# A change to a kernel

A Trainium2 kernel in raw Bass. Each change is traced through the code before it is run; then its result is given, and at the end why.

## The inputs

From the reference program:

~~~python
D_MODEL = 1024
BATCH = 1
SEQ = 512
DEPTH = 1
EPS = 1e-6
CONV_CH = 512
CONV_K = 31
N_HEADS = 8
HEAD_DIM = 64
ATT_W = N_HEADS * HEAD_DIM
N_IDX_HEADS = 4
IDX_DIM = 64
TOPK_MAX = 256
Q_BLOCK = 128
NUM_BUCKETS = 32
MAX_DISTANCE = 128
SSM_HEADS = 8
SSM_HEAD_DIM = 64
SSM_INNER = SSM_HEADS * SSM_HEAD_DIM
SSM_GROUPS = 2
SSM_STATE = 128
SSM_CONV_K = 4
SSM_XBC = SSM_INNER + 2 * SSM_GROUPS * SSM_STATE
CHUNK = 128
D_MIX = CONV_CH + ATT_W + SSM_INNER
COL_SIZES = [CONV_CH, CONV_CH,
             ATT_W, ATT_W, ATT_W,
             N_IDX_HEADS * IDX_DIM, IDX_DIM, N_IDX_HEADS,
             SSM_INNER, SSM_XBC, SSM_HEADS]
SPLITS = [int(v) for v in np.cumsum(COL_SIZES)[:-1]]
D_IN = int(sum(COL_SIZES))
D_FF = 2816
FFN_CONV_K = 3
kernel_name = "hybrid_conv_dsa_ssd_block"
_drawn_inputs = setup_inputs
def setup_inputs(seed: int = 0) -> dict:
    key = jax.random.key(seed)
    ks = jax.random.split(key, 24)
    f32 = jnp.float32
    nrm = lambda k, shape, scale: jax.random.normal(k, shape, f32) * scale
    gain = lambda k, shape: 1.0 + 0.05 * jax.random.normal(k, shape, f32)
    dt0 = jnp.exp(jax.random.uniform(ks[14], (DEPTH, SSM_HEADS), f32, math.log(1e-3), math.log(1e-1)))
    return {
        "x": jax.random.normal(ks[0], (BATCH, SEQ, D_MODEL), f32),
        "rel_bias": nrm(ks[1], (NUM_BUCKETS, N_HEADS), 0.1),
        "norm_mix_g": gain(ks[2], (DEPTH, D_MODEL)),
        "w_in": nrm(ks[3], (DEPTH, D_MODEL, D_IN), D_MODEL ** -0.5),
        "conv_dw_w": nrm(ks[4], (DEPTH, CONV_K, CONV_CH), CONV_K ** -0.5),
        "conv_dw_b": nrm(ks[5], (DEPTH, CONV_CH), 0.02),
        "conv_ln_g": gain(ks[6], (DEPTH, CONV_CH)),
        "conv_ln_b": nrm(ks[7], (DEPTH, CONV_CH), 0.02),
        "q_norm_g": gain(ks[8], (DEPTH, HEAD_DIM)),
        "k_norm_g": gain(ks[9], (DEPTH, HEAD_DIM)),
        "ssm_conv_w": nrm(ks[10], (DEPTH, SSM_CONV_K, SSM_XBC), SSM_CONV_K ** -0.5),
        "ssm_conv_b": nrm(ks[11], (DEPTH, SSM_XBC), 0.02),
        "dt_bias": dt0 + jnp.log(-jnp.expm1(-dt0)),
        "a_log": jnp.log(jax.random.uniform(ks[12], (DEPTH, SSM_HEADS), f32, 1.0, 16.0)),
        "d_skip": gain(ks[13], (DEPTH, SSM_HEADS)),
        "ssm_norm_g": gain(ks[15], (DEPTH, SSM_INNER)),
        "w_out": nrm(ks[16], (DEPTH, D_MIX, D_MODEL), D_MIX ** -0.5),
        "norm_ffn_g": gain(ks[17], (DEPTH, D_MODEL)),
        "w_up": nrm(ks[18], (DEPTH, D_MODEL, 2 * D_FF), D_MODEL ** -0.5),
        "ffn_conv_w": nrm(ks[19], (DEPTH, FFN_CONV_K, 2 * D_FF), FFN_CONV_K ** -0.5),
        "ffn_conv_b": nrm(ks[20], (DEPTH, 2 * D_FF), 0.02),
        "w_down": nrm(ks[21], (DEPTH, D_FF, D_MODEL), D_FF ** -0.5),
    }
def setup_inputs(seed=0):
    import zlib
    import numpy as np
    out = dict(_drawn_inputs(seed))
    spreads = {}
    factors = {'rel_bias': 7.377,
     'conv_dw_b': 4.379,
     'conv_ln_g': 2.891,
     'conv_ln_b': 8.0,
     'q_norm_g': 8.0,
     'k_norm_g': 8.0,
     'ssm_conv_b': 3.871,
     'd_skip': 4.747,
     'ffn_conv_b': 4.471}
    for name, (base, spread) in spreads.items():
        noise = np.random.default_rng([zlib.crc32(name.encode()), seed]).standard_normal(out[name].shape)
        drawn = base * np.exp(spread * noise) if base else spread * noise
        out[name] = __import__('jax').numpy.asarray(drawn.astype(out[name].dtype))
    for name, factor in factors.items():
        out[name] = (out[name] * factor).astype(out[name].dtype)
    return out
~~~

## The kernel

This version passes the check below. Parts that the changes do not touch are left out, as marked.

~~~python
from contextlib import ExitStack
import numpy as np
import concourse.bass as bass
from concourse import mybir
ALU = mybir.AluOpType
ACT = mybir.ActivationFunctionType
AX_X = mybir.AxisListType.X
F32 = mybir.dt.float32
F32R = mybir.dt.float32r
BF16 = mybir.dt.bfloat16
P = 128
SEQ, DM = 512, 1024
NT = SEQ // P
KD = DM // P
EPS = 1e-6
CONV_CH, CONV_K = 512, 31
NH, HD = 8, 64
NPAIR = NH // 2
NIH, ID = 4, 64
TOPK = 128
NBUCKET, MAXDIST = 32, 128
SH, SP_, SG, SK = 8, 64, 2, 4
D_FF, FK = 2816, 3
NF = D_FF // P
COLS = np.cumsum([0, CONV_CH, CONV_CH, 512, 512, 512, NIH * ID, ID, NIH, 512, 1024, SH])
C_CA, C_CG, C_Q, C_K, C_V, C_IQ, C_IK, C_IW, C_Z, C_XBC, C_DT = [int(v) for v in COLS[:-1]]
MASKED = -3.0e38
TAKEN = -3.3e38
NG = 640
R_CB, R_LG, R_LB, R_SW, R_SB, R_FB = 0, 4, 8, 12, 44, 52
R_QG, R_KG = 96, 97
N_ROW0 = 98
R_CW = N_ROW0
R_FW = R_CW + CONV_K * 4
N_PRM = R_FW + FK * 2 * NF
MIX_TILE = {"att": 4, "conv": 0, "ssm": 8}
CHUNKS = [("iq", 0)]
for what in "qkv":
    CHUNKS += [(what, 0), (what, 1)]
CHUNKS += [("conv", j) for j in range(4)] + [("xbc", j) for j in range(4)] + [("z", 0), ("z", 1)]
CHUNKS += [("out", (g, half)) for g in MIX_TILE for half in range(2)]
UP0 = len(CHUNKS)
CHUNKS += [("up", j) for j in range(NF)]
DN0 = len(CHUNKS)
CHUNKS += [("down", j) for j in range(NF // 2)]
NSLOT = 2
UNIT_AT = [2 * u for u in range(16)]
BF_CONSTS = 3
def bucket_onehot():
    n = np.maximum(511 - np.arange(NG), 0)
    nf = np.maximum(n, 1).astype(np.float32)
    half = NBUCKET // 2
    large = half + (np.log(nf / np.float32(half)) / np.float32(np.log(MAXDIST / half))
                    * np.float32(NBUCKET - half)).astype(np.int32)
    b = np.where(n < half, n, np.minimum(large, NBUCKET - 1))
    return (np.arange(NBUCKET)[:, None] == b[None, :]).astype(np.float32)
TOP_SLOTS = (9, 34)
DW_SLOTS = (38, 49, 69)
SSD_SLOTS = (67, 71, 76, 80)
DW_POOL = 1
POOL_COLS = 640
POOL_LO = [c for c in range(UP0) if CHUNKS[c] not in (("k", 1), ("v", 1))]
def turn_banks(b):
    return 1 if 2 * P * (b + 1) <= 512 else 2
def make_plan():
    slots = [[("mg", n // 4, n % 4)] for n in range(4 * UP0)]
    front = [[] for _ in slots]
    def put(n, *steps):
        slots[n] += steps
    fill = [[] for _ in slots]
    for c in range(1, UP0 + 1):
        fill[4 * c - 4].append(("hi", c))
        fill[4 * c - 3].append(("lo", c))
    def spread(steps, a, b):
        for i, st_ in enumerate(steps):
            fill[a + i * (b - a + 1) // len(steps)].append(st_)
    at = {c: 4 * n for n, c in enumerate(CHUNKS[:UP0])}
    put(2, ("ev", "iq", 0))
    put(3, ("small",), ("ev", "ik", 0), ("ev", "iq", 1))
    put(4, ("iwT",), ("dt", 0))
    put(6, ("dt", 1))
    put(8, ("dt", 2))
    for n, b in ((5, 1), (6, 2), (8, 3)):
        put(n, *[("idx", b, h) for h in range(NIH)])
    rounds = [(k, b, r) for r in range(TOPK // 8) for k in ("topmax", "topmark") for b in (1, 2, 3)]
    spread(rounds, *TOP_SLOTS)
    put(TOP_SLOTS[1] + 1, *[("sel", b) for b in (1, 2, 3)])
    put(1, ("gtab",))
    for h in range(NH):
        put(11 + h, ("tbias", h))
    for w, what in enumerate("qk"):
        n = at[(what, 1)]
        for t in range(NT):
            put(n + 1 + t, ("qkev", what, t))
        fill[n + 4].append(("qkms", what))
        front[n + 7].append(("qkn", what))
        put(n + 8, ("qkT", what, 0), ("qkT", what, 1))
        put(n + 9, ("qkT", what, 2), ("qkT", what, 3))
    for t in range(NT):
        put(at[("v", 1)] + 1 + t, ("ev", "v", t))
    a0 = at[("v", 1)] + 4
    for u in range(NT * NPAIR):
        b, hp = divmod(u, NPAIR)
        n = a0 + UNIT_AT[u]
        put(n, ("score", u, b, hp))
        front[n + 1].append(("logit", u, b, hp))
        front[n + 2].append(("share", u))
        for e in range(turn_banks(b)):
            put(n + 2 + e, ("turn", u, b, hp, e))
            front[n + 3 + e].append(("evT", u, b, e))
        n += 2 + turn_banks(b)
        put(n, ("pv", u, b, hp))
        if hp == NPAIR - 1:
            front[n + 1].append(("attout", b))
    for j in range(4):
        n = at[("conv", j)]
        put(n + 2, ("ev", "cg", j))
        put(n + 4, ("ev", "ca", j))
    for n in (1, 3):
        fill[at[("conv", n)] + 5] += [("glu", n - 1), ("glu", n)]
    d0, d1, d2 = DW_SLOTS
    spread([("dw", 0, i) for i in range(CONV_K)], d0, d1)
    spread([("dwp", DW_POOL, i) for i in range(1, CONV_K)], d0, d2 - 5)
    spread([("dw", DW_POOL, i) for i in range(CONV_K)], d0 + 1, d2 - 4)
    spread([("dw", j, i) for i in range(CONV_K) for j in (2, 3)], d1 + 1, d2)
    for t in range(NT):
        put(d2 + 1 + t // 2, ("ln", t))
        front[d2 + 2 + t // 2].append(("lnn", t))
    for j in range(4):
        put(d2 + 4 + j // 2, ("lnT", j))
    for m in range(8):
        n = at[("xbc", 0)] + 2 * m + 2
        put(n, ("xbase", m))
        put(n + 1, *[("xtap", m, i) for i in range(1, SK)])
    s0 = at[("z", 0)] + 2
    put(s0, ("silux",), ("cs",))
    put(s0 + 1, *[("xt", t) for t in range(NT)])
    for t in range(NT):
        put(at[("z", 1)] + 1 + t, ("ev", "z", t))
    put(at[("z", 1)] + 5, ("siluz",))
    for t, n in enumerate(SSD_SLOTS):
        put(n, ("csr", t))
        front[n + 1].append(("seg", t))
        put(n + 1, ("ssd", t))
        front[n + 2].append(("sct", t))
        put(n + 2, ("yd", t))
        front[n + 3].append(("ssdout", t))
        put(n + 3, ("ysq", t))
        put(n + 4, ("yms", t))
        front[n + 5].append(("yn", t))
        put(n + 5, ("yT", t))
        front[n + 6].append(("ssdT", t))
    for t in range(NT):
        put(at[("out", ("ssm", 0))] + 2 + t, ("sq2", t, 0))
    for c in range(at[("out", ("att", 0))], 4 * UP0 - 1):
        (g, half), t = CHUNKS[c // 4][1], c % 4
        put(c + 1, ("wo", g, half, t))
    last = 4 * UP0 - 1
    for t in range(NT - 1):
        put(last - 3 + t + 1, ("sq2", t, 1))
        if t < NT - 2:
            front[last - 3 + t + 2].append(("norm2", t))
            put(last - 3 + t + 2, ("h2", t))
            if t < NT - 3:
                put(last - 3 + t + 3, ("h2ev", t))
    return [step for parts in zip(front, slots, fill) for part in parts for step in part] + [
        ("wo", "ssm", 1, NT - 1), ("sq2", NT - 1, 1), ("norm2", NT - 2), ("h2", NT - 2),
        ("h2ev", NT - 3), ("norm2", NT - 1), ("h2", NT - 1), ("h2ev", NT - 2), ("h2ev", NT - 1)]
PLAN = [("norm", t) for t in range(NT)] + [("hi", 0), ("lo", 0)]
PLAN += [("wsplit",), ("prm",)] + make_plan()
def make_groups():
    acc, aux, out, step = [], [], [], {}
    n = n_out = 0
    def group(*key):
        nonlocal n
        acc.append(key)
        n += 1
        step[key] = n
    for s in PLAN:
        k = s[0]
        if k in ("prm", "tbias", "idx", "ln", "lnT", "qkT", "cs", "iwT", "yT"):
            aux.append(s)
        elif k == "score":
            aux += [("score", s[1], e) for e in range(2)]
        elif k == "turn":
            aux.append(("turn", s[1], s[4]))
        elif k in ("norm", "h2"):
# ... lines 188 to 240 left out
HIGH = []
# ... lines 242 to 244 left out
    elif s[0] in ("attout", "ssdT"):
# ... lines 246 to 249 left out
FFN_BANK = [(len(ACC) + i) % 4 for i in range(4)]
ROUND0 = [(len(ACC) + i) // 4 for i in range(4)]
RING = {}
for ring, groups, first, count in (("acc", ACC, 0, 4), ("aux", AUX, 4, 3), ("out", OUT, 7, 1)):
    for n, g in enumerate(groups):
        RING[g] = (ring, n, first + n % count, n // count)
DOWN_BANK = [7, 4, 5, 6] + FFN_BANK
DRAINS = [(len(ACC) + 3 - b) // 4 for b in range(4)]
DRAINS += [sum(RING[g][2] == b for g in AUX) for b in (4, 5, 6)] + [len(OUT)]
def build(nc, x, rel_bias, norm_mix_g, w_in, conv_dw_w, conv_dw_b, conv_ln_g, conv_ln_b, q_norm_g,
# ... lines 260 to 263 left out
    gdram = nc.dram_tensor("distance_table", (NH, NG), F32, kind="Internal").ap()
    with ExitStack() as ctx:
        base = (nc.sbuf_base + 63) // 64 * 64
        top = [base]
        def at(name, shape, dt, offset=None):
            size = (int(np.prod(shape[1:])) * (2 if dt == BF16 else 4) + 31) // 32 * 32
            if offset is None:
                offset = top[0]
                top[0] += size
            return nc.alloc_sbuf_tensor_at(name, shape, dt, offset=offset)
        def region(kb):
            o = top[0]
            top[0] += int(kb * 1024)
            return o
        K = 1024
# ... lines 279 to 284 left out
        prm = at("prm", [P, N_PRM], F32)
        st = at("stats", [P, 832], F32)
        wraw = at("w_raw", [P, NSLOT, 2048], F32)
        whi = at("w_hi", [P, NSLOT, 2048], F32R)
        wlo = at("w_lo", [P, NSLOT, 2048], F32R)
        hhi = at("h_hi", [P, KD, SEQ], F32R)
        hlo = at("h_lo", [P, KD, SEQ], F32R)
        r2 = region(16)
        mix0 = top[0]
        r1, r3, r4, r5, r6, r7, rs = (region(kb) for kb in (16, 16, 16, 10.5, 16, 16, 8))
        x_sb = at("x_in", [P, NT, DM], F32, r2)
        xn = at("x_normed", [P, NT, DM], F32, r6)
        rows = at("param_rows", [P, 4, P], F32, rs)
        gm_row = at("gm_row", [P, DM], F32, r3)
        ws_raw = at("small_raw", [P, KD, ID + 12], F32, r4)
        ws_hi = at("small_hi", [P, KD, ID + 12], F32R, r4 + 4608)
        ws_lo = at("small_lo", [P, KD, ID + 12], F32R, r4 + 9216)
        oneh = at("onehot_sb", [NBUCKET, NG], F32, r7)
        relb = at("relb", [NBUCKET, NH], F32, r7 + 2560)
        gsb = at("gsb", [NH, NG], F32, r7 + 3 * K)
        jrev = at("jrev", [P, P], F32, r7 + 6 * K)
        trev = at("trev", [P, NH, 512], F32, r6)
        tbias = at("tbias", [P, NH, 512], F32, r2)
        iqT = at("iqT", [P, 2, SEQ], F32, r3)
        ikT = at("ikT", [P, SEQ], F32, r3 + 4 * K)
        iwT = at("iwdtT", [P, SEQ], F32, rs + 2 * K)
        relu = at("relu", [P, 2, 512], F32, r3 + 6 * K)
        rank = at("rank", [P, 3, 512], F32, r3 + 10 * K)
        selm = at("sel_mask", [P, 256 + 384 + 512], BF16, r5 + 8 * K)
        ident_b = at("ident_bf", [P, P], BF16, r5 + 8 * K + 2304)
        sqs = at("sq", [P, 2, 512], F32, rs + 4 * K)
        neg_l = at("neg_l", [P, P], F32, r1)
# ... lines 317 to 357 left out
        MIX = {"att": (att_hi, att_lo), "conv": (conv_hi, conv_lo), "ssm": (ssm_hi, ssm_lo)}
        free = [0]
        def col(n):
            free[0] += n
            return st[:, free[0] - n:free[0]]
# ... lines 363 to 380 left out
        bank = [ctx.enter_context(nc.psum_tensor(f"bank{b}", [P, 512], F32)) for b in range(8)]
        def sem(name):
            return ctx.enter_context(nc.semaphore(name))
# ... lines 384 to 391 left out
        w_hi_ready, w_lo_ready = sem("w_hi_ready"), sem("w_lo_ready")
        pool_lo_ready = sem("pool_lo_ready")
        ws_hi_ready, ws_lo_ready = sem("ws_hi_ready"), sem("ws_lo_ready")
        acc_step, aux_done, out_done = sem("acc_step"), sem("aux_done"), sem("out_done")
        drained = [sem(f"drained{b}") for b in range(8)]
        dve_step, act_step, pool_step = sem("dve_step"), sem("act_step"), sem("pool_step")
        hi_evac = sem("hi_evac")
# ... lines 399 to 428 left out
        def ps(*key):
            return bank[RING[key][2]]
        def finished(eng, *key):
            ring, n = RING[key][:2]
            if ring in ("acc", "out"):
                eng.wait_ge(acc_step if ring == "acc" else out_done, STEP[key])
            else:
                eng.wait_ge(aux_done, n + 1)
        def evacuated(eng, *key):
            eng.wait_ge(drained[RING[key][2]], RING[key][3] + 1)
        def drain(ins, *key):
            ins.then_inc(drained[RING[key][2]], 1)
        def claim(eng, *key):
            if RING[key][3]:
                eng.wait_ge(drained[RING[key][2]], RING[key][3])
# ... lines 444 to 456 left out
        def part_lo(eng, c, ready):
            cols = slice(0, POOL_COLS) if ready is pool_lo_ready else \
                slice(POOL_COLS if c in POOL_LO else 0, 2048)
            eng.wait_ge(w_hi_ready, c + 1)
            slot = c % NSLOT
            eng.tensor_tensor(wlo[:, slot, cols], wraw[:, slot, cols],
                              whi[:, slot, cols].bitcast(F32), ALU.subtract).then_inc(ready, 1)
        @block.sync
        def _(sp):
            def load(c):
                what, i = CHUNKS[c]
                if c >= NSLOT:
                    sp.wait_ge(w_lo_ready, c - NSLOT + 1)
                    if c - NSLOT in POOL_LO:
                        sp.wait_ge(pool_lo_ready, POOL_LO.index(c - NSLOT) + 1)
                slot = wraw[:, c % NSLOT, :]
                done = w_landed[c % NSLOT]
# ... lines 474 to 501 left out
            def put_rows(r, v):
                sp.dma_start(rows[r % P:r % P + v.shape[0], r // P, :], v).then_inc(s_rows, 16)
            def vec(v):
                return v.rearrange("o (r c) -> (o r) c", c=P)
# ... lines 506 to 509 left out
            for c0, n, at_ in ((C_IK, ID, 0), (C_IW, NIH, ID), (C_DT, SH, ID + NIH)):
                sp.dma_start(ws_raw[:, :, at_:at_ + n], wsrc[:, :, c0:c0 + n]).then_inc(s_small, 16)
            sp.dma_start(oneh[:, :], onehot).then_inc(s_oneh, 16)
            sp.dma_start(relb[:, :], rel_bias).then_inc(s_oneh, 16)
            load(1)
            for w, v in enumerate((dt_bias, a_log, d_skip)):
# ... lines 516 to 531 left out
            for s in PLAN:
                if s[0] == "lo" and s[1] + NSLOT < UP0 + 2:
                    load(s[1] + NSLOT)
                elif s[0] == "gtab":
                    evacuated(sp, "gt", 0)
                    evacuated(sp, "gt", 1)
                    sp.dma_start(gdram, gsb[:, :]).then_inc(s_gout, 16)
                    sp.wait_ge(s_gout, 16)
                    finished(sp, "hT", NT - 1, 1)
# ... lines 541 to 550 left out
            with sp.Fori(0, NF // 2 - 1) as n:
                for s in range(2):
                    c = UP0 + 2 + s
                    sp.wait_ge(w_lo_ready, n * 2 + (c - NSLOT + 1))
                    dst = wraw[:, c % NSLOT, :].rearrange("p (k s n) -> p k s n", k=KD, s=2)
                    for v, c0 in enumerate((D_FF, 0)):
# ... lines 557 to 568 left out
        def _(pool):
            n_link = [0]
            def link(ins):
                n_link[0] += 1
                ins.then_inc(pool_step, 1)
                pool.wait_ge(pool_step, n_link[0])
# ... lines 575 to 583 left out
            link(pool.affine_select(out=neg_q[:, :], in_=neg_l[:, :], compare_op=ALU.is_ge,
                                    fill=MASKED, base=0, pattern=[[-1, P]], channel_multiplier=1))
            link(pool.affine_select(out=neg_l[:, :], in_=neg_l[:, :], compare_op=ALU.is_ge,
                                    fill=MASKED, base=0, pattern=[[1, P]], channel_multiplier=-1))
            pool.affine_select(out=jrev[:, :], in_=jrev[:, :], compare_op=ALU.not_equal, fill=1.0,
                               base=-(P - 1), pattern=[[1, P]], channel_multiplier=1)\
                .then_inc(s_const, 1)
            def inverse_root(out_, in_, ready):
                n = out_.free_size()
                pool.tensor_tensor(out_, in_, half_neg[:, 0:n], ALU.pow).then_inc(ready, 1)
            for s in PLAN:
                k = s[0]
                if k == "norm":
                    t = s[1]
                    pool.wait_ge(ms_ready, t + 1)
                    inverse_root(rstd[:, t:t + 1], ssq[:, t:t + 1], rstd_ready)
                elif k == "qkms":
                    which = "qk".index(s[1])
                    pool.wait_ge(qkms_ready, which + 1)
                    inverse_root(rqk[:, 32 * which:32 * which + 32],
                                 ssqk[:, 32 * which:32 * which + 32], rqk_ready)
                elif k == "dw" and s[1] == DW_POOL:
                    _, j, i = s
                    if i == 0:
# ... lines 608 to 615 left out
                elif k == "seg":
                    t = s[1]
                    if t == 0:
# ... lines 619 to 623 left out
                        pool.wait_ge(ecs_ready, 1)
                        pool.wait_ge(dw_taps[DW_POOL], CONV_K)
                    else:
                        finished(pool, "yd", t - 1)
# ... lines 628 to 632 left out
                    def per_head(ap):
                        return ap.unsqueeze(2).to_broadcast([P, SH, SP_])
# ... lines 635 to 652 left out
        def _(act):
            n_link = [0]
            def link(ins):
                n_link[0] += 1
                ins.then_inc(act_step, 1)
                act.wait_ge(act_step, n_link[0])
            def high(out_, in_):
                act.activation(out_, in_, ACT.Copy).then_inc(hi_evac, 1)
            def take(dst, *key):
                finished(act, *key)
                drain(act.activation(dst, ps(*key)[:, :], ACT.Copy), *key)
            def split_hi(c):
                act.wait_ge(w_landed[c % NSLOT], 32 * (c // NSLOT + 1))
                if c >= NSLOT:
                    act.wait_ge(acc_step, STEP[("chunk", c - NSLOT)])
                act.activation(whi[:, c % NSLOT, :], wraw[:, c % NSLOT, :], ACT.Copy)\
                    .then_inc(w_hi_ready, 1)
            act.dma_start(gm_row[:, :], norm_mix_g.to_broadcast([P, DM])).then_inc(s_gm, 16)
            act.wait_ge(s_const, 1)
            act.activation(warm[:, 0:1], half_neg[:, 0:1], ACT.Square)
            def norm_hi(dst, key, t):
                for g in range(2):
                    finished(act, key, t, g)
                    high(dst[:, 4 * g:4 * g + 4, P * t:P * t + P],
                         ps(key, t, g)[:, :].rearrange("p (k q) -> p k q", k=4))
            for s in PLAN:
                k = s[0]
                if k == "prm":
                    finished(act, "prm")
                    drain(act.activation(prm[:, :], ps("prm")[:, 0:N_PRM], ACT.Copy), "prm")
                elif k == "gtab":
                    for i in range(2):
                        finished(act, "gt", i)
                        n = 512 if i == 0 else NG - 512
                        drain(act.activation(gsb[:, 512 * i:512 * i + n], ps("gt", i)[0:NH, 0:n],
                                             ACT.Copy), "gt", i)
                elif k == "norm":
                    t = s[1]
                    act.wait_ge(s_x[t], 16)
                    act.activation(xn[:, t, :], x_sb[:, t, :], ACT.Square,
                                   accum_out=ssq[:, t:t + 1]).then_inc(ssq_ready, 1)
                    if t:
                        norm_hi(hhi, "hT", t - 1)
                elif k == "wsplit":
                    norm_hi(hhi, "hT", NT - 1)
                    act.wait_ge(s_small, 48)
                    act.activation(ws_hi[:, :, :], ws_raw[:, :, :], ACT.Copy).then_inc(ws_hi_ready, 1)
                elif k == "ev":
                    _, what, i = s
                    if what == "ik":
                        finished(act, "ik", 0)
                        for lo_ in (0, ID):
                            link(act.activation(ikT[lo_:lo_ + ID, :], ps("ik", 0)[0:ID, :],
                                                ACT.Copy))
                        drain(act.activation(iwT[ID:ID + 12, :], ps("ik", 0)[ID:ID + 12, :],
                                             ACT.Copy), "ik", 0)
                        continue
                    dst = {"iq": iqT, "v": v_tok, "z": z_tok, "cg": u_acc, "ca": u_in}.get(what)
                    take(dst[:, i, :], what, i)
# ... lines 712 to 728 left out
                elif k == "idx":
                    _, b, h = s
                    i = (b - 1) * NIH + h
                    W = P * (b + 1)
# ... lines 733 to 757 left out
                    act.activation(xbcT[:, m, :], ps("xbc", m)[:, :], ACT.Identity,
                                   bias=prm[:, R_SB + m:R_SB + m + 1],
                                   scale=prm[:, R_SW + 24 + m:R_SW + 25 + m])\
# ... lines 761 to 777 left out
                elif k == "share":
                    u = s[1]
                    W = P * (u // NPAIR + 1)
# ... lines 781 to 785 left out
                elif k == "evT":
                    _, u, b, e = s
                    W = P * (b + 1)
# ... lines 789 to 828 left out
                elif k == "ysq":
                    t = s[1]
                    act.wait_ge(yg_ready, t + 1)
                    if t == 0:
                        act.wait_ge(dw_taps[DW_POOL], CONV_K)
                    act.activation(dump[:, :], yb[:, :], ACT.Square,
                                   accum_out=yss[:, t:t + 1]).then_inc(yss_ready, 1)
# ... lines 836 to 840 left out
                elif k == "dwp":
# ... lines 842 to 847 left out
                    act.activation(tapped[i % 2][:, 0:SEQ - i], u_in[:, j, 0:SEQ - i], ACT.Copy,
                                   scale=prm[:, c:c + 1]).then_inc(dwp_ready, 1)
                elif k == "sq2":
                    _, t, half = s
# ... lines 852 to 869 left out
            with act.Fori(0, NF // 2) as n:
                for s in range(2):
                    c = UP0 + s + 1
                    act.wait_ge(w_landed[c % NSLOT], n * 32 + 32 * (c // NSLOT + 1))
                    if s == 0:
                        act.wait_ge(acc_step, n * 4 + STEP0)
                    else:
                        act.wait_ge(acc_step, n * 4 + STEP0 + 2)
                    act.activation(whi[:, c % NSLOT, :], wraw[:, c % NSLOT, :], ACT.Copy)\
                        .then_inc(w_hi_ready, 1)
                    act.wait_ge(gg_ready, n * 2 + (s + 1))
                    for v in range(2):
                        act.wait_ge(acc_step, n * 4 + STEP0 + 2 * s + v + 1)
                        tile = n * 2 + (s + (NF if v == 0 else 0))
                        act.activation(fbuf[:, 2 * s + v, :],
# ... lines 885 to 896 left out
        def _(dve):
            n_link = [0]
            def link(ins):
                n_link[0] += 1
                ins.then_inc(dve_step, 1)
                dve.wait_ge(dve_step, n_link[0])
            def wait_high(key):
                dve.wait_ge(hi_evac, HIGH.index(key) + 1)
            def norm_lo(key, t):
                for g in range(2):
                    dve.wait_ge(hi_evac, HIGH.index((key, t, g)) + 1)
                    c = (slice(None), slice(4 * g, 4 * g + 4), slice(P * t, P * t + P))
                    drain(dve.tensor_tensor(hlo[c], ps(key, t, g)[:, :]
                                            .rearrange("p (k q) -> p k q", k=4),
                                            hhi[c].bitcast(F32), ALU.subtract), key, t, g)
            for s in PLAN:
                k = s[0]
                if k == "norm":
                    t = s[1]
                    c = ssq[:, t:t + 1]
                    dve.wait_ge(ssq_ready, t + 1)
                    dve.tensor_scalar(c, c, 1.0 / DM, EPS, ALU.mult, ALU.add).then_inc(ms_ready, 1)
                    if t == 0:
                        dve.wait_ge(s_gm, 16)
                    dve.wait_ge(rstd_ready, t + 1)
                    dve.scalar_tensor_tensor(out=xn[:, t, :], in0=x_sb[:, t, :],
                                             scalar=rstd[:, t:t + 1], in1=gm_row[:, :],
                                             op0=ALU.mult, op1=ALU.mult).then_inc(xn_ready, 1)
                    if t:
                        norm_lo("hT", t - 1)
                elif k == "wsplit":
                    norm_lo("hT", NT - 1)
                    dve.tensor_scalar(ident_b[:, :], ident[:, :], 1.0, None, ALU.mult)\
                        .then_inc(bf_ready, 1)
                    dve.tensor_scalar(neg_qb[:, :], neg_q[:, :], 1.0, None, ALU.mult)\
                        .then_inc(bf_ready, 1)
                    dve.tensor_scalar(neg_lb[:, :], neg_l[:, :], 1.0, None, ALU.mult)\
                        .then_inc(bf_ready, 1)
                    dve.wait_ge(ws_hi_ready, 1)
                    dve.tensor_tensor(ws_lo[:, :, :], ws_raw[:, :, :], ws_hi[:, :, :].bitcast(F32),
                                      ALU.subtract).then_inc(ws_lo_ready, 1)
# ... lines 938 to 980 left out
                elif k == "idx":
                    _, b, h = s
                    i = (b - 1) * NIH + h
                    W = P * (b + 1)
# ... lines 985 to 1007 left out
                elif k == "sel":
                    b = s[1]
                    W = P * (b + 1)
                    dve.wait_ge(top_step[b], 2 * (TOPK // 8))
                    dve.tensor_scalar(selm[:, SEL0[b]:SEL0[b] + W], rank[:, b - 1, 0:W],
                                      0.5 * (MASKED + TAKEN), MASKED, ALU.is_gt, ALU.mult)\
# ... lines 1014 to 1027 left out
                elif k == "qkn":
# ... lines 1029 to 1031 left out
                    for t in range(NT):
                        v3 = tok[:, t, :].rearrange("p (h c) -> p h c", h=NH)
                        c = 32 * w + NH * t
                        dve.tensor_tensor(v3, v3, rqk[:, c:c + NH].unsqueeze(2)
                                          .to_broadcast([P, NH, HD]), ALU.mult).then_inc(qkn_ready, 1)
                elif k == "logit":
                    _, u, b, hp = s
                    W = P * (b + 1)
# ... lines 1040 to 1070 left out
                        out=xbcT[:, m, i:], in0=ps("xbc", m)[:, 0:SEQ - i], scalar=prm[:, c:c + 1],
# ... lines 1072 to 1156 left out
                elif k == "sq2":
                    _, t, half = s
                    c = ssq2[:, t, 0:1]
                    dve.wait_ge(ssq2_ready, SQ2.index(s) + 1)
                    if half == 0:
                        dve.tensor_scalar(c, c, 1.0 / DM, EPS, ALU.mult, ALU.add)\
# ... lines 1163 to 1179 left out
                elif k == "lnn":
                    t = s[1]
                    dve.wait_ge(lnr_ready, t + 1)
                    for j in range(4):
                        dve.wait_ge(dw_taps[j], CONV_K)
                    drain(dve.tensor_scalar(u_tok[:, t, :], ps("ln", t)[:, :], mv[:, t, 0:1],
                                            lnr[:, t:t + 1], ALU.subtract, ALU.mult), "ln", t)
# ... lines 1187 to 1205 left out
            with dve.Fori(0, NF // 2) as n:
                for s in range(2):
                    c = UP0 + s + 1
                    dve.wait_ge(w_hi_ready, n * 2 + (c + 1))
                    dve.tensor_tensor(wlo[:, c % NSLOT, :], wraw[:, c % NSLOT, :],
                                      whi[:, c % NSLOT, :].bitcast(F32), ALU.subtract)\
                        .then_inc(w_lo_ready, 1)
                    for v in range(2):
                        dve.wait_ge(f_ready, n * 4 + (2 * s + v + 1))
# ... lines 1215 to 1238 left out
            for t in range(NT):
                for half in range(2):
                    i = 2 * t + half
                    dve.wait_ge(acc_step, STEP[("chunk", len(CHUNKS) - 2)] + i + 1)
                    dve.tensor_tensor(y_out[:, i, :], bank[DOWN_BANK[i]][:, :],
                                      x2[:, t, 512 * half:512 * half + 512], ALU.add)\
                        .then_inc(y_ready, 1)
        @block.tensor
        def _(pe):
            def product(o, terms, first=True, last=True):
                n = len(terms)
                for i, (whi_, wlo_, mhi, mlo) in enumerate(terms):
                    for q, (a, b) in enumerate(((whi_, mhi), (whi_, mlo), (wlo_, mhi))):
                        ins = pe.matmul(o, a, b, start=first and i == 0 and q == 0,
                                        stop=last and i == n - 1 and q == 2)
                return ins
            def turn(o, in_):
                n = in_.shape[0]
                return pe.transpose(o, in_, ident[0:n, 0:n])
            def channels(c, v, o, ks):
                h, l = (w[:, c % NSLOT, :].rearrange("p (k s n) -> p k s n", k=KD, s=2)
                        for w in (whi, wlo))
                return product(o, [(h[:, kk, v], l[:, kk, v], hhi[:, kk, :], hlo[:, kk, :])
                                   for kk in ks], first=ks[0] == 0, last=ks[-1] == KD - 1)
            def turn_norm(src, key, t):
                for g in range(2):
                    if key == "h2T":
                        pe.wait_ge(x2n_ready, 2 * t + g + 1)
                    claim(pe, key, t, g)
                    for kk in range(4):
                        ins = turn(ps(key, t, g)[:, P * kk:P * kk + P],
                                   src[:, t, P * (4 * g + kk):P * (4 * g + kk) + P])
                    ins.then_inc(aux_done, 1)
            for s in PLAN:
                k = s[0]
                if k == "norm":
                    if s[1] == 0:
                        pe.wait_ge(s_const, 1)
# ... lines 1277 to 1289 left out
                elif k == "small":
                    pe.wait_ge(ws_lo_ready, 1)
                    claim(pe, "ik", 0)
                    product(ps("ik", 0)[0:ID + 12, :],
                            [(ws_hi[:, kk, :], ws_lo[:, kk, :], hhi[:, kk, :], hlo[:, kk, :])
                             for kk in range(KD)]).then_inc(aux_done, 1)
                elif k == "iwT":
                    evacuated(pe, "ik", 0)
# ... lines 1298 to 1303 left out
                elif k == "gtab":
                    pe.wait_ge(s_oneh, 32)
                    for i in range(2):
                        claim(pe, "gt", i)
                        n = 512 if i == 0 else NG - 512
                        pe.matmul(ps("gt", i)[0:NH, 0:n], relb[:, :], oneh[:, 512 * i:512 * i + n],
                                  start=True, stop=True).then_inc(aux_done, 1)
                elif k == "mg":
                    _, c, q = s
                    what, i = CHUNKS[c]
                    if q == 0:
                        pe.wait_ge(w_lo_ready, c + 1)
                        if c in POOL_LO:
                            pe.wait_ge(pool_lo_ready, POOL_LO.index(c) + 1)
                    if c == 0 and q == 0:
                        for t in range(NT):
                            for g in range(2):
                                evacuated(pe, "hT", t, g)
                    if what in ("iq", "xbc", "conv"):
                        key = ("cg" if q < 2 else "ca", i) if what == "conv" else \
                            (what, 2 * i + q // 2)
                        if q % 2 == 0:
                            claim(pe, *key)
                        ks = range(4 * (q % 2), 4 * (q % 2) + 4)
                        ins = channels(c, q // 2, ps(*key)[:, :], ks)
                        if q % 2:
                            ins.then_inc(acc_step, 1)
                        continue
                    w_h, w_l = (w[:, c % NSLOT, :].rearrange("p (k n) -> p k n", k=4)
                                for w in (whi, wlo))
                    whole = what == "out"
                    if whole:
# ... lines 1336 to 1354 left out
                    if whole or i == 1 or q == 3:
                        ins.then_inc(acc_step, 1)
                elif k == "tbias":
                    pe.wait_ge(s_trev, 16)
# ... lines 1359 to 1361 left out
                elif k == "idx":
# ... lines 1363 to 1367 left out
                    pe.matmul(ps(*s)[:, 0:P * (b + 1)], iqT[r, h // 2, P * b:P * b + P],
                              ikT[r, 0:P * (b + 1)], start=True, stop=True).then_inc(aux_done, 1)
                elif k == "qkT":
                    tok = q_tok if s[1] == "q" else k_tok
                    pe.wait_ge(qkn_ready, NT * ("qk".index(s[1]) + 1))
                    claim(pe, *s)
                    for t in range(NT):
                        ins = turn(ps(*s)[:, P * t:P * t + P], tok[:, t, P * s[2]:P * s[2] + P])
                    ins.then_inc(aux_done, 1)
                elif k == "score":
# ... lines 1378 to 1380 left out
                    W = P * (b + 1)
# ... lines 1382 to 1390 left out
                    for e in range(2):
                        r = slice(HD * e, HD * e + HD)
                        pe.matmul(ps("score", u, e)[:, 0:W], qT[r, hp, P * b:P * b + P],
                                  kT[r, hp, 0:W], start=False, stop=True).then_inc(aux_done, 1)
                elif k == "turn":
                    _, u, b, hp, bank_ = s
                    W = P * (b + 1)
# ... lines 1398 to 1493 left out
                elif k == "ln":
                    for j in range(4):
                        pe.wait_ge(dw_taps[j], CONV_K)
                    claim(pe, *s)
                    for j in range(4):
# ... lines 1499 to 1510 left out
            with pe.Fori(0, NF // 2) as n:
                for s in range(2):
                    c = UP0 + s
                    pe.wait_ge(w_lo_ready, n * 2 + (c + 1))
                    for v in range(2):
                        i = 2 * s + v
                        pe.wait_ge(drained[FFN_BANK[i]], n + ROUND0[i])
                        channels(c, v, bank[FFN_BANK[i]][:, :], range(KD)).then_inc(acc_step, 1)
            for j in range(NF // 2):
                c = DN0 + j
                pe.wait_ge(w_lo_ready, c + 1)
                pe.wait_ge(glo_ready, 2 * j + 3)
                w_h, w_l = (w[:, c % NSLOT, :].rearrange("p (k n) -> p k n", k=2)
                            for w in (whi, wlo))
                for t in range(NT):
                    q = slice(P * t, P * t + P)
                    for half in range(2):
# ... lines 1528 to 1535 left out
                        if j == NF // 2 - 1 or (t, half) == (NT - 1, 1):
                            ins.then_inc(acc_step, 1)
_INS = ["x", "rel_bias", "norm_mix_g", "w_in", "conv_dw_w", "conv_dw_b", "conv_ln_g", "conv_ln_b",
        "q_norm_g", "k_norm_g", "ssm_conv_w", "ssm_conv_b", "dt_bias", "a_log", "d_skip",
        "ssm_norm_g", "w_out", "norm_ffn_g", "w_up", "ffn_conv_w", "ffn_conv_b", "w_down"]
def kernel(**inputs):
    import concourse.bacc as bacc
    from concourse.bass_utils import run_bass_kernel_spmd
    nc = bacc.Bacc("TRN2", target_bir_lowering=False, num_devices=1)
    arrays = {f"in_{n}": np.ascontiguousarray(inputs[n]) for n in _INS}
    arrays["in_onehot"] = bucket_onehot()
    args = [nc.dram_tensor(n, a.shape, mybir.dt.from_np(a.dtype), kind="ExternalInput").ap()
            for n, a in arrays.items()]
    out = nc.dram_tensor("out_x", (1, SEQ, DM), F32, kind="ExternalOutput").ap()
    build(nc, *args, out)
    r = run_bass_kernel_spmd(nc, [arrays], core_ids=[0])
    return r.results[0]["out_x"]
~~~

## The check

Each version is built for the chip and then run in the instruction-level simulator with its race detector on. The run must end, and the outputs must be finite and agree with the reference within bounds. A version can fail by a data race, a semaphore race, a deadlock, NaN or inf, wrong values, a read of memory that it has not written, or a refusal by the build. The simulator fills memory that was never written with NaN and refuses most reads of bytes that still belong to an earlier tile.

## Change 1, to the kernel above

~~~diff
--- before.py
+++ after.py
@@ -34,17 +34,18 @@
 R_FW = R_CW + CONV_K * 4
 N_PRM = R_FW + FK * 2 * NF
 MIX_TILE = {"att": 4, "conv": 0, "ssm": 8}
-CHUNKS = [("iq", 0)]
+CHUNKS = [("iq", 0), ("conv", 0), ("conv", 1)]
 for what in "qkv":
     CHUNKS += [(what, 0), (what, 1)]
-CHUNKS += [("conv", j) for j in range(4)] + [("xbc", j) for j in range(4)] + [("z", 0), ("z", 1)]
+CHUNKS += [("conv", 2), ("conv", 3)] + [("xbc", j) for j in range(4)] + [("z", 0), ("z", 1)]
 CHUNKS += [("out", (g, half)) for g in MIX_TILE for half in range(2)]
 UP0 = len(CHUNKS)
 CHUNKS += [("up", j) for j in range(NF)]
 DN0 = len(CHUNKS)
 CHUNKS += [("down", j) for j in range(NF // 2)]
 NSLOT = 2
-UNIT_AT = [2 * u for u in range(16)]
+PE_MASK = LOGIT = SEGACT = True
+UNIT_AT = [0, 1, 2, 3, 4, 6, 7, 9, 11, 13, 15, 17, 19, 21, 23, 25]
 BF_CONSTS = 3
 def bucket_onehot():
     n = np.maximum(511 - np.arange(NG), 0)
@@ -54,12 +55,13 @@
                     * np.float32(NBUCKET - half)).astype(np.int32)
     b = np.where(n < half, n, np.minimum(large, NBUCKET - 1))
     return (np.arange(NBUCKET)[:, None] == b[None, :]).astype(np.float32)
-TOP_SLOTS = (9, 34)
-DW_SLOTS = (38, 49, 69)
-SSD_SLOTS = (67, 71, 76, 80)
-DW_POOL = 1
+TOP_SLOTS = {1: (9, 36), 2: (9, 42), 3: (9, 48)}
+DW_SLOTS = [(15, 44), (14, 52), (42, 66), (46, 69)]
+LN_SLOT = 69
+SSD_SLOTS = (64, 68, 72, 76)
+DW_POOL = 0
 POOL_COLS = 640
-POOL_LO = [c for c in range(UP0) if CHUNKS[c] not in (("k", 1), ("v", 1))]
+POOL_LO = []
 def turn_banks(b):
     return 1 if 2 * P * (b + 1) <= 512 else 2
 def make_plan():
@@ -75,16 +77,16 @@
         for i, st_ in enumerate(steps):
             fill[a + i * (b - a + 1) // len(steps)].append(st_)
     at = {c: 4 * n for n, c in enumerate(CHUNKS[:UP0])}
-    put(2, ("ev", "iq", 0))
-    put(3, ("small",), ("ev", "ik", 0), ("ev", "iq", 1))
+    put(2, ("prm",))
+    put(3, ("ev", "iq", 0), ("ev", "iq", 1), ("small",), ("ev", "ik", 0))
     put(4, ("iwT",), ("dt", 0))
     put(6, ("dt", 1))
     put(8, ("dt", 2))
     for n, b in ((5, 1), (6, 2), (8, 3)):
         put(n, *[("idx", b, h) for h in range(NIH)])
-    rounds = [(k, b, r) for r in range(TOPK // 8) for k in ("topmax", "topmark") for b in (1, 2, 3)]
-    spread(rounds, *TOP_SLOTS)
-    put(TOP_SLOTS[1] + 1, *[("sel", b) for b in (1, 2, 3)])
+    for b in (1, 2, 3):
+        spread([(k, b, r) for r in range(TOPK // 8) for k in ("topmax", "topmark")], *TOP_SLOTS[b])
+        fill[TOP_SLOTS[b][1]].append(("sel", b))
     put(1, ("gtab",))
     for h in range(NH):
         put(11 + h, ("tbias", h))
@@ -98,7 +100,7 @@
         put(n + 9, ("qkT", what, 2), ("qkT", what, 3))
     for t in range(NT):
         put(at[("v", 1)] + 1 + t, ("ev", "v", t))
-    a0 = at[("v", 1)] + 4
+    a0 = at[("v", 1)] + 2
     for u in range(NT * NPAIR):
         b, hp = divmod(u, NPAIR)
         n = a0 + UNIT_AT[u]
@@ -116,13 +118,12 @@
         n = at[("conv", j)]
         put(n + 2, ("ev", "cg", j))
         put(n + 4, ("ev", "ca", j))
-    for n in (1, 3):
-        fill[at[("conv", n)] + 5] += [("glu", n - 1), ("glu", n)]
-    d0, d1, d2 = DW_SLOTS
-    spread([("dw", 0, i) for i in range(CONV_K)], d0, d1)
-    spread([("dwp", DW_POOL, i) for i in range(1, CONV_K)], d0, d2 - 5)
-    spread([("dw", DW_POOL, i) for i in range(CONV_K)], d0 + 1, d2 - 4)
-    spread([("dw", j, i) for i in range(CONV_K) for j in (2, 3)], d1 + 1, d2)
+        fill[(n if j else at[("conv", 1)]) + 5].append(("glu", j))
+        a, b = DW_SLOTS[j]
+        spread([("dw", j, i) for i in range(CONV_K)], a, b)
+        if j == DW_POOL:
+            spread([("dwp", j, i) for i in range(1, CONV_K)], a - 1, b - 1)
+    d2 = LN_SLOT
     for t in range(NT):
         put(d2 + 1 + t // 2, ("ln", t))
         front[d2 + 2 + t // 2].append(("lnn", t))
@@ -166,8 +167,9 @@
     return [step for parts in zip(front, slots, fill) for part in parts for step in part] + [
         ("wo", "ssm", 1, NT - 1), ("sq2", NT - 1, 1), ("norm2", NT - 2), ("h2", NT - 2),
         ("h2ev", NT - 3), ("norm2", NT - 1), ("h2", NT - 1), ("h2ev", NT - 2), ("h2ev", NT - 1)]
-PLAN = [("norm", t) for t in range(NT)] + [("hi", 0), ("lo", 0)]
-PLAN += [("wsplit",), ("prm",)] + make_plan()
+PLAN = [("sqx", 0), ("norm", 0), ("sqx", 1), ("sqx", 2), ("norm", 1), ("sqx", 3), ("hTev", 0),
+        ("norm", 2), ("hTev", 1), ("norm", 3), ("hTev", 2), ("hi", 0), ("hTev", 3), ("lo", 0),
+        ("wsplit",)] + make_plan()
 def make_groups():
     acc, aux, out, step = [], [], [], {}
     n = n_out = 0
@@ -299,10 +301,10 @@
         ws_raw = at("small_raw", [P, KD, ID + 12], F32, r4)
         ws_hi = at("small_hi", [P, KD, ID + 12], F32R, r4 + 4608)
         ws_lo = at("small_lo", [P, KD, ID + 12], F32R, r4 + 9216)
-        oneh = at("onehot_sb", [NBUCKET, NG], F32, r7)
-        relb = at("relb", [NBUCKET, NH], F32, r7 + 2560)
-        gsb = at("gsb", [NH, NG], F32, r7 + 3 * K)
-        jrev = at("jrev", [P, P], F32, r7 + 6 * K)
+        oneh = at("onehot_sb", [NBUCKET, NG], F32, r5)
+        relb = at("relb", [NBUCKET, NH], F32, r5 + 2560)
+        gsb = at("gsb", [NH, NG], F32, r5 + 3 * K)
+        jrev = at("jrev", [P, P], F32, r5 + 6 * K)
         trev = at("trev", [P, NH, 512], F32, r6)
         tbias = at("tbias", [P, NH, 512], F32, r2)
         iqT = at("iqT", [P, 2, SEQ], F32, r3)
@@ -593,7 +595,7 @@
                 pool.tensor_tensor(out_, in_, half_neg[:, 0:n], ALU.pow).then_inc(ready, 1)
             for s in PLAN:
                 k = s[0]
-                if k == "norm":
+                if k == "sqx":
                     t = s[1]
                     pool.wait_ge(ms_ready, t + 1)
                     inverse_root(rstd[:, t:t + 1], ssq[:, t:t + 1], rstd_ready)
@@ -686,15 +688,14 @@
                         n = 512 if i == 0 else NG - 512
                         drain(act.activation(gsb[:, 512 * i:512 * i + n], ps("gt", i)[0:NH, 0:n],
                                              ACT.Copy), "gt", i)
-                elif k == "norm":
+                elif k == "sqx":
                     t = s[1]
                     act.wait_ge(s_x[t], 16)
                     act.activation(xn[:, t, :], x_sb[:, t, :], ACT.Square,
                                    accum_out=ssq[:, t:t + 1]).then_inc(ssq_ready, 1)
-                    if t:
-                        norm_hi(hhi, "hT", t - 1)
+                elif k == "hTev":
+                    norm_hi(hhi, "hT", s[1])
                 elif k == "wsplit":
-                    norm_hi(hhi, "hT", NT - 1)
                     act.wait_ge(s_small, 48)
                     act.activation(ws_hi[:, :, :], ws_raw[:, :, :], ACT.Copy).then_inc(ws_hi_ready, 1)
                 elif k == "ev":
@@ -911,21 +912,22 @@
                                             hhi[c].bitcast(F32), ALU.subtract), key, t, g)
             for s in PLAN:
                 k = s[0]
-                if k == "norm":
+                if k == "sqx":
                     t = s[1]
                     c = ssq[:, t:t + 1]
                     dve.wait_ge(ssq_ready, t + 1)
                     dve.tensor_scalar(c, c, 1.0 / DM, EPS, ALU.mult, ALU.add).then_inc(ms_ready, 1)
+                elif k == "norm":
+                    t = s[1]
                     if t == 0:
                         dve.wait_ge(s_gm, 16)
                     dve.wait_ge(rstd_ready, t + 1)
                     dve.scalar_tensor_tensor(out=xn[:, t, :], in0=x_sb[:, t, :],
                                              scalar=rstd[:, t:t + 1], in1=gm_row[:, :],
                                              op0=ALU.mult, op1=ALU.mult).then_inc(xn_ready, 1)
-                    if t:
-                        norm_lo("hT", t - 1)
+                elif k == "hTev":
+                    norm_lo("hT", s[1])
                 elif k == "wsplit":
-                    norm_lo("hT", NT - 1)
                     dve.tensor_scalar(ident_b[:, :], ident[:, :], 1.0, None, ALU.mult)\
                         .then_inc(bf_ready, 1)
                     dve.tensor_scalar(neg_qb[:, :], neg_q[:, :], 1.0, None, ALU.mult)\
@@ -1260,6 +1262,14 @@
                         for w in (whi, wlo))
                 return product(o, [(h[:, kk, v], l[:, kk, v], hhi[:, kk, :], hlo[:, kk, :])
                                    for kk in ks], first=ks[0] == 0, last=ks[-1] == KD - 1)
+            def first_pass(w, h, first, last):
+                w = w[:, 0, :].rearrange("p (k s n) -> p k s n", k=KD, s=2)
+                for v in range(2):
+                    for kk in range(KD):
+                        ins = pe.matmul(ps("iq", v)[:, :], w[:, kk, v], h[:, kk, :],
+                                        start=first and kk == 0, stop=last and kk == KD - 1)
+                    if last:
+                        ins.then_inc(acc_step, 1)
             def turn_norm(src, key, t):
                 for g in range(2):
                     if key == "h2T":
@@ -1311,14 +1321,26 @@
                 elif k == "mg":
                     _, c, q = s
                     what, i = CHUNKS[c]
+                    if c == 0:
+                        if q == 0:
+                            pe.wait_ge(w_hi_ready, 1)
+                            pe.wait_ge(hi_evac, HIGH.index(("hT", NT - 1, 1)) + 1)
+                            first_pass(whi, hhi, True, False)
+                        elif q == 1:
+                            for t in range(NT):
+                                for g in range(2):
+                                    evacuated(pe, "hT", t, g)
+                            first_pass(whi, hlo, False, False)
+                        elif q == 2:
+                            pe.wait_ge(w_lo_ready, 1)
+                            if c in POOL_LO:
+                                pe.wait_ge(pool_lo_ready, 1)
+                            first_pass(wlo, hhi, False, True)
+                        continue
                     if q == 0:
                         pe.wait_ge(w_lo_ready, c + 1)
                         if c in POOL_LO:
                             pe.wait_ge(pool_lo_ready, POOL_LO.index(c) + 1)
-                    if c == 0 and q == 0:
-                        for t in range(NT):
-                            for g in range(2):
-                                evacuated(pe, "hT", t, g)
                     if what in ("iq", "xbc", "conv"):
                         key = ("cg" if q < 2 else "ca", i) if what == "conv" else \
                             (what, 2 * i + q // 2)
~~~

### Trace

1. Hunks in order.
- `CHUNKS`: conv 0 and 1 move to indices 1 and 2. q is 3, 4; k is 5, 6; v is 7, 8; conv 2, 3 are 9, 10; xbc is 11 to 14; z is 15, 16; out starts at 17.
- `UNIT_AT` is compressed; `PE_MASK`, `LOGIT`, `SEGACT` are new names.
- `TOP_SLOTS`, `DW_SLOTS`, `LN_SLOT`, `SSD_SLOTS`, `DW_POOL = 0`, `POOL_LO = []`.
- `make_plan`: `prm` at slot 2, iq evacuations at slot 3, per-block topk and sel, `a0` at v1 + 2, per-tile glu and dw.
- `PLAN` head: `sqx`, `norm`, `hTev`.
- `oneh`, `relb`, `gsb`, `jrev` move from `r7` to `r5`.
- Pool, ACT and DVE branches split for `sqx` and `hTev`.
- PE: `first_pass` handles chunk 0.

2. Does the new head deadlock on aux banks 4, 5, 6? Groups hT(t,g) are n = 2t+g. norm 1 g 1 is n=3, bank 4, and needs `drained[4]` >= 1 from hTev 0. ACT reaches hTev 0 after four Squares, which wait only on `s_x`. DVE reaches it after sqx 3, which needs `ssq_ready` 4. Neither needs PE's n=3. n=5 needs n=2 (hTev 1), and n=7 needs n=4 (hTev 2). DVE's norm 3 needs only `rstd_ready` 4. No cycle.

3. Is xn safe? ACT's Square writes `xn[:, t, :]`, then `ssq_ready`, DVE, `ms_ready`, Pool, `rstd_ready`, and then DVE overwrites it. All four sqx steps keep increasing t, so the counts match. The waits on each edge are explicit.

4. `first_pass`: v=0 goes to bank 0 and v=1 to bank 1, both round 0, so the missing `claim` would have had nothing to wait for. `start` is true only at kk=0 of the first pass in each bank. The Trainium skill's PSUM page says this clears bits of that one bank only, so the later passes accumulate. `stop` comes in the third pass.

5. Its operands: whi is covered by `w_hi_ready` 1; hhi by the hi_evac count for hT(3,1); hlo by eight `evacuated` waits before q=1; wlo by `w_lo_ready` 1. With `POOL_LO` empty, DVE's `part_lo` takes columns 0 to 2048. acc_step gains 1 for iq 0 and 1 for iq 1, in the same order as the old groups. The evacuations now stand at slot 3, after the q=2 increments. Closed.

6. Attention ring with unit spacing 1: u0 at 34, u1 at 35, u2 at 36. The aux order is S0,S0,S1,S1,T0,S2,S2,T1. S1's second group reuses S0's first, drained by logit 0 in front[35]. T0 reuses S0's second. S2 reuses S1, drained in front[36]. T1 reuses T0, drained by evT 0 in front[37]. In the middle, u8 at 45 gives T8e0 at 47 and T8e1 at 48, with evT in front[48]. Block outputs: pv 3 at 40, attout 0 in front[41], pv 4 at slot 41. Last: u15 at 59, pv at 63, attout 3 in front[64], csr 0 after it in slot 64. No plan-order inversion.

7. Masks: sel 1 at fill[36] against u4 at 38; sel 2 at 42 against u8 at 45; sel 3 at 48 against u12 at 53. Each precedes its user.

8. Conv: conv 0 evacuates at 6 and 8, conv 1 at 10 and 12, and glu 0 and glu 1 are at fill[13]. dw 1 starts at 14, dwp at 14, dw 0 at 15. conv 2 glu is at 41 with dw from 42; conv 3 glu is at 45 with dw from 46. The Pool pair: dwp i is at 13+i, while dw i is at 15 for i=0 and at 14+i afterwards. `tapped[i % 2]` makes dwp 2 (slot 15) depend on dw 0 (slot 15), and dw was spread first. At i=30, dwp is at 43 and dw at 44. Order holds.

9. Does early conv overlay live bytes? jrev at r5+6K ends at 6.5K, below `selm` at r5+8K. tbias reads it until slot 18. The declarations of `tapped`, `u_in`, `u_acc` and the token buffers are left out, so whether they alias `sqs` or `trev`, live at these slots, cannot be settled from the printed lines.

10. SSD: conv inputs first. xbase 7 is at 60 and xtap 7 at 61, `silux` and `cs` at 62, xt at 63, csr 0 at 64. Pool's seg 0 in front[65] needs `dw_taps[0]` at 31, ending at slot 44. Those inputs are earlier.

11. The gate z: z1 has index 16, so `at[("z", 1)]` is 64. ev z is at 65 to 68, and `put(at[("z", 1)] + 5, ("siluz",))` is at slot 69. That position did not move, because the number of chunks before it is the same. Formerly ssdout 0 was `front[67 + 3]`, slot 70, right after siluz. Now `SSD_SLOTS[0]` is 64, so ssdout 0 is in front[67] and `("ysq", 0)` in slot 67. Both precede siluz. ssdout 1 is in front[71], after it.

12. Does anything before siluz need it? ACT's ysq begins with `act.wait_ge(yg_ready, t + 1)` and then squares `yb` for the statistic of the gated norm. The name `yg` and the order ssdout, ysq, yms, yn indicate y multiplied by silu(z) before the norm. The ssdout body is left out. If ssdout makes `yg_ready` from the silu'd z, it must wait for siluz. If siluz has an ACT step, ACT reaches it only past ysq 0, which waits `yg_ready` 1. That is a closed cycle: ACT at slot 67 on DVE, DVE in front[67] on ACT's slot 69. If siluz finishes on DVE, that engine's own stream holds it behind ssdout 0.

13. Could the gate be applied in yn instead? yn 0 is in front[69], still ahead of siluz in slot 69; an ACT-only siluz would then be reachable, with no cycle. The squared `yb` behind `yg_ready` speaks against that reading.

14. LN: ln is at 70 and 71, lnn in front[71] and front[72], lnT at 73 and 74; dw 3 ends at 69. The out chunks start at 68. wo att is drained one slot later each. These are consistent.

15. The head, first_pass, the rings and the tap pipeline close. The most exposed place is slot 67: ssdout 0 and ysq 0 precede the siluz they appear to depend on, and a cycle there would be met on every schedule. Second is an overlay of the early conv scratch, a possible race that cannot be decided from printed lines. The forecast is a hang between ACT's ysq 0 and DVE's ssdout 0.

Verdict before the run: it deadlocks (chance of passing: 36 in 100).

### Result

The version deadlocked.

~~~text
DeadlockException: Deadlock detected!
simulate(): machine quiescent with 12 timeline(s) still parked — deadlock:
  Core 0: ACT waits for DVE, DVE waits for ACT.
  The program has branches, so an instruction said to be still to come may never run.
  Core 0: ACT is stuck at I-1076 (EventSemaphore, just before kernel.py:835): yg_ready (Sem175) is 0 and must be >= 1. DVE I-2128 (TensorTensor, kernel.py:1120) would add 1, but DVE is stuck at it; 3 more instructions would add to it.
  Core 0: DVE is stuck at I-2128 (TensorTensor, kernel.py:1120): z_ready (Sem171) is 0 and must be >= 1. ACT I-1099 (Activation, kernel.py:770) would add 1, but comes 17 instructions after I-1076, where ACT is stuck.
  Core 0: PL is stuck at I-472 (TensorTensor, kernel.py:595): yms_ready (Sem177) is 0 and must be >= 1. DVE I-2134 (TensorScalarPtr, kernel.py:1137) would add 1, but comes 3 instructions after I-2128
~~~

## Trying a fix

Step 12 found this cycle. ACT's ysq 0 waits for `yg_ready` 1 from DVE I-2128; DVE waits there for `z_ready` 1 from ACT I-1099, 17 instructions past I-1076. The `SSD_SLOTS` line must put ssdout 0 after slot 69; `siluz` cannot precede slot 67, holding `ev z 3` at 68.

~~~diff
--- before.py
+++ after.py
@@ -59,5 +59,5 @@
 DW_SLOTS = [(15, 44), (14, 52), (42, 66), (46, 69)]
 LN_SLOT = 69
-SSD_SLOTS = (64, 68, 72, 76)
+SSD_SLOTS = (67, 71, 76, 80)
 DW_POOL = 0
 POOL_COLS = 640
~~~

ssdout 0 moves to front[70] and ysq 0 to slot 70, both behind siluz in slot 69 on every engine. The later tiles take the spacing of the passing kernel, whose z, ln and out slots are the same, so the bank order of the tail should agree with it. The risk left is an overlay or tail race that the deadlock hid, since the early conv and topk schedule stays and many buffer declarations are left out. Passing is more likely than not. Chance of passing: 73 in 100.

The patched version passed the check.

The run confirms that the patched version ends, with no race reported and the outputs within bounds; it was not run on a chip. The patch cures the fault and gives up the earlier `SSD_SLOTS`, by three or four slots per tile. The cause's "must put ssdout 0 after slot 69" is too strict: `siluz` could follow `ev z 3` in slot 68, with `ssdout` 0 in `front[69]`.

## Why change 1 failed

The deciding rule comes from the code and the message: each engine issues its own stream in `PLAN` order, so two waits that each stand ahead of the other's increment never clear. Before the change, `SSD_SLOTS[0]` of 67 put `ssdout` 0 in `front[70]`, behind `siluz`. The Trainium skill's hang page lists unsatisfiable semaphore waits as a cause of hangs, so a chip would hang too.

The trace in hindsight. The forecast was right. Steps 11 and 12 decided it: slot 67 against slot 69, and the wait on `yg_ready` ahead of `siluz`.

Step 8 is false in "`tapped[i % 2]` makes dwp 2 (slot 15) depend on dw 0 (slot 15)". The `dwp` steps start at 1, so `dwp` 2 is the first writer of `tapped[0]`. The first reuse is `dwp` 3 in slot 16, after `dw` 1 in slot 15. The order still holds.

Step 12 inferred the `ssdout` and `siluz` bodies, which are left out. The message confirms both waits and rules out step 13's reading. It does not name the step of I-1099, but the wait on `z_ready` cleared once `ssdout` 0 and `ysq` 0 stood behind `siluz`. Step 9's overlay doubt rested on omitted declarations. The patched version keeps the early conv slots and reported no race, which settles it for the simulator only.

To carry over. When stages of a static plan shared by several in-order engines are moved earlier, recompute the slot of every producer placed by a separate formula, and check that the engine which issues it meets, ahead of it, no wait that depends on it, directly or through another engine's waits.
